# A change to a kernel

A Trainium2 kernel in Tile. Each change is traced through the code before it is run; then its result is given, and at the end why.

## The inputs

From the reference program:

~~~python
D_MODEL = 2048
BATCH = 1
SEQ = 256
DEPTH = 1
PLE_DIM = 256
N_HEADS = 16
HEAD_DIM = 128
D_ATTN = N_HEADS * HEAD_DIM
D_RNN = ((4 * D_MODEL // 3 + 255) // 256) * 256
N_RNN_BLOCKS = 16
RNN_BLOCK = D_RNN // N_RNN_BLOCKS
CONV_WIDTH = 4
LRU_C = 8.0
D_FF = ((8 * D_MODEL + 3 * 256 - 1) // (3 * 256)) * 256
Q_BLOCK = 128
EPS = 1e-6
IN_WIDTHS = (D_RNN, D_RNN, D_ATTN, D_ATTN, D_ATTN, D_MODEL, D_MODEL)
D_IN = sum(IN_WIDTHS)
IN_SPLIT_POINTS = tuple(int(v) for v in np.cumsum(IN_WIDTHS)[:-1])
kernel_name = "hybrid_rglru_stickbreaking_block"
_drawn_inputs = setup_inputs
def setup_inputs(seed: int = 0) -> dict:
    key = jax.random.key(seed)
    ks = jax.random.split(key, 24)
    f32 = jnp.float32
    def nrm(k, shape, fan_in):
        return jax.random.normal(k, shape, f32) * (fan_in ** -0.5)
    def gain(k, shape):
        return 1.0 + 0.02 * jax.random.normal(k, shape, f32)
    u = jax.random.uniform(ks[9], (DEPTH, D_RNN), f32, 0.9, 0.999)
    s = u ** (1.0 / LRU_C)
    lru_lambda = jnp.log(s) - jnp.log1p(-s)
    return {
        "x": jax.random.normal(ks[0], (BATCH, SEQ, D_MODEL), f32),
        "p": jax.random.normal(ks[1], (DEPTH, BATCH, SEQ, PLE_DIM), f32),
        "g_mix": gain(ks[2], (DEPTH, D_MODEL)),
        "w_in": nrm(ks[3], (DEPTH, D_MODEL, D_IN), D_MODEL),
        "conv_w": nrm(ks[4], (DEPTH, CONV_WIDTH, D_RNN), CONV_WIDTH),
        "conv_b": 0.02 * jax.random.normal(ks[5], (DEPTH, D_RNN), f32),
        "w_rg_a": nrm(ks[6], (DEPTH, N_RNN_BLOCKS, RNN_BLOCK, RNN_BLOCK), RNN_BLOCK),
        "b_rg_a": 0.02 * jax.random.normal(ks[7], (DEPTH, D_RNN), f32),
        "w_rg_x": nrm(ks[8], (DEPTH, N_RNN_BLOCKS, RNN_BLOCK, RNN_BLOCK), RNN_BLOCK),
        "b_rg_x": 0.02 * jax.random.normal(ks[10], (DEPTH, D_RNN), f32),
        "lru_lambda": lru_lambda,
        "q_gain": gain(ks[11], (DEPTH, HEAD_DIM)),
        "k_gain": gain(ks[12], (DEPTH, HEAD_DIM)),
        "w_rnn_out": nrm(ks[13], (DEPTH, D_RNN, D_MODEL), D_RNN),
        "w_attn_out": nrm(ks[14], (DEPTH, D_ATTN, D_MODEL), D_ATTN),
        "w_o": nrm(ks[15], (DEPTH, D_MODEL, D_MODEL), D_MODEL),
        "g_ffn": gain(ks[16], (DEPTH, D_MODEL)),
        "w_ffn_gu": nrm(ks[17], (DEPTH, D_MODEL, 2 * D_FF), D_MODEL),
        "w_ffn_down": nrm(ks[18], (DEPTH, D_FF, D_MODEL), D_FF),
        "g_ple": gain(ks[19], (DEPTH, D_MODEL)),
        "w_ple_gate": nrm(ks[20], (DEPTH, D_MODEL, D_MODEL), D_MODEL),
        "w_ple_proj": nrm(ks[21], (DEPTH, PLE_DIM, D_MODEL), PLE_DIM),
    }
def setup_inputs(seed=0):
    import zlib
    import numpy as np
    out = dict(_drawn_inputs(seed))
    spreads = {}
    factors = {'g_mix': 5.507,
     'b_rg_a': 8.0,
     'b_rg_x': 8.0,
     'q_gain': 8.0,
     'k_gain': 8.0,
     'g_ffn': 4.468,
     'g_ple': 64.0,
     'conv_b': 2.697}
    for name, (base, spread) in spreads.items():
        noise = np.random.default_rng([zlib.crc32(name.encode()), seed]).standard_normal(out[name].shape)
        drawn = base * np.exp(spread * noise) if base else spread * noise
        out[name] = __import__('jax').numpy.asarray(drawn.astype(out[name].dtype))
    for name, factor in factors.items():
        out[name] = (out[name] * factor).astype(out[name].dtype)
    return out
~~~

## The kernel

This version passes the check below. Parts that the changes do not touch are left out, as marked.

~~~python
import math
from contextlib import ExitStack, contextmanager, nullcontext
import concourse.bass as bass
import concourse.tile as tile
from concourse import mybir
from concourse._compat import with_exitstack
F32 = mybir.dt.float32
F32R = mybir.dt.float32r
AF = mybir.ActivationFunctionType
ALU = mybir.AluOpType
P = 128
S = 256
D = 2048
DR = 2816
DA = 2048
DFF = 5632
PLE = 256
NB = 16
RB = DR // NB
HD = 128
EPS = 1e-6
KD = D // P
KR = DR // P
NPR = KR // 2
NPD = KD // 2
NHP = 8
FQ = [16, 16, 12]
FQ0 = [0, 16, 32]
NG = 11
A1, A2, A3, A4 = [("S", i, 2) for i in (1, 2, 3, 4)]
B1, B2, B3, B4 = [("S", i, 3) for i in (1, 2, 3, 4)]
FIRST3 = ["11", A1, 6, "T1", A2, 7, "T2", "21", "22", A3, "T3", 8, A4, 9, "T4", 10, 11, 12, 13, 14, 15]
EVEN3 = ["11", A1, 6, "T1", A2, 7, "21", 8, "T2", 9, "22", A3, 10, "T3", 11, A4, 12, "T4", 13, 14, 15]
EVEN4 = ["11", A1, 8, B1, "T1", 9, A2, B2, 10, "21", "T2", 11, "22", A3, 12, B3, "T3", 13, A4, B4, 14, "T4", 15]
LONG = ["11", 8, A1, 9, B1, "T1", 10, A2, 11, B2, "T2", 12, "21", 13, "22", A3, 14, B3, "T3", 15, A4, 16, B4, 17, "T4",
        18, 19, 20, 21]
TWELVE = [("S", 1, 0), ("S", 1, 1), 4, ("S", 2, 0), 5, ("S", 2, 1), 6, ("S", 3, 0), 7, ("S", 3, 1), 8, ("S", 4, 0), 9,
          ("S", 4, 1), 10, 11]
TWO = (0, 1)
FOUR = ("gu", "v", "ro", "qk")
LAST_GROUP = ("pg", 1)
W_BUFS = 4
RAW_AHEAD = 12.0
SUMS_AHEAD = 2
JOINS_AT = (0.0, 1.3, 2.7, 4.0)
TURNED_AT = {"first": (5, 7, 9, 11), "twelve": (4, 6, 8, 10), "even": (9, 11, 13, 15)}
NEG = -1e30
def pairs_of(name):
    if name[:2] == "dn":
        q = int(name[2])
        return [FQ0[q] // 2 + i for i in range(3 if FQ[q] == 16 else 2)]
    return (0, 1, 2, 3) if name in FOUR else (0, 1, 2)
def is_sum(x):
    return isinstance(x, str) or isinstance(x, tuple) and x[0] == "S"
def products(x, two=TWO):
    if isinstance(x, int):
        return [("2", (x, 0), None, 0), ("4", (x, 1), None, 0), ("3", (x, 0), None, 1), ("8", (x, 1), None, 1)]
    bank = {"11": "B", "T1": "5", "T2": "B", "T3": "B", "21": "2", "22": "3", "T4": "4"}
    if isinstance(x, str):
        return [(bank[x], x, p, c) for c, p in enumerate(two)]
    k = {1: ("11", "21"), 2: ("T1", "T2"), 3: ("22", "T3"), 4: ("T4",)}[x[1]]
    return [(bank[y], y, x[2], c) for c, y in enumerate(k)]
C_XR, C_GR, C_Q, C_K, C_V, C_GTR, C_GTA = 0, 22, 44, 60, 76, 92, 108
PC_CW, PC_CB, PC_BA, PC_BX, PC_LAM = 0, 88, 110, 132, 154
PC_GM, PC_GF, PC_GP, PC_QG, PC_KG = 176, 192, 208, 224, 225
NPC = 226
ATT_AT = (2, 7, 11)
ATT_FROM = (-1, 6, 14, 21, 29, 36, 43, 51)
TURN_AT = (None, None, 10, 12, 26, 30, 42, 49)
def rg_k_tiles(j):
    b0 = (P * j) // RB
    b1 = (P * j + P - 1) // RB
    k0 = (RB * b0) // P
    k1 = (RB * (b1 + 1) - 1) // P
    return list(range(k0, k1 + 1))
GATE_R_AT = {9: 2, 10: 3}
def plan():
    out = []
    def dense(w, m, ks, tag=0, nt=2):
        out.append(((w, m, tag), [(w, k, m + e) for k in ks for e in range(nt)]))
    def proj(c0, p):
        dense("in", c0 + 2 * p, range(KD))
    def gates(p):
        t = []
        for w in ("rga", "rgx"):
            for e in range(2):
                t += [(w, k, 2 * p + e) for k in rg_k_tiles(2 * p + e)]
        if len(t) <= 16:
            out.append((("rg", p), t))
        else:
            h = len(t) // 2
            out.append((("rg", p), t[:h]))
            out.append((("rg2", p), t[h:]))
    def block(c0, b):
        out.append((("blk", c0, b), [("in", k, c0 + 4 * b + e) for k in range(KD) for e in range(4)]))
    def tokens(name, g, w, cols, slots):
        for x in slots:
            if isinstance(x, int):
                t = [(w, x, m) for c in cols for m in c]
            elif x[0] == "x":
                t = [("pp", k, m) for k in range(2) for m in cols[x[1]]]
            elif isinstance(x, tuple):
                p = 2 * x[2]
                t = {1: [(p, 0), (p + 1, 0)], 2: [(p + 1, 1), (p, 1)]}.get(x[1], [])
                t = [(w, k, m) for k, c in t for m in cols[c]]
            elif x in ("T2", "T3", "T4"):
                t = []
            else:
                r, c = {"11": (0, 0), "21": (1, 0), "22": (1, 1), "T1": (0, 1)}[x]
                t = [(w, 2 * p + r, m) for p in pairs_of(name)[:2] for m in cols[c]]
            out.append((("tok", name, g, x), t))
    for stage, g, w, c0, c1, slots in HEAD:
        tokens(stage, g, w, [list(range(c, c + 4)) for c in (c0, c1)], slots)
    proj(C_XR, 0)
    proj(C_XR, 1)
    for p in range(NPR):
        proj(C_GR, p)
        if p + 2 < NPR:
            proj(C_XR, p + 2)
        gates(p)
        if p in GATE_R_AT:
            block(C_GTR, GATE_R_AT[p])
    for stage, g, w, c0, c1, slots in TAIL:
        if w is None:
            block(c0, g)
            continue
        tokens(stage, g, w, [list(range(c, c + 4)) for c in (c0, c1)], slots)
    return out
def tail():
    def wide(name, w, slots, c=0):
        return [(name, g, w, c + 8 * g, c + 8 * g + 4, slots[g]) for g in range(2)]
    def blocks(*cs):
        return [("blk", b, None, c, None, None) for c, b in cs]
    def gu(*gs):
        return [("gu", g, "gu", 4 * g, 44 + 4 * g, EVEN4 if g else FIRST3) for g in gs]
    def dn(q):
        k, p = FQ0[q], FQ0[q] // 2
        slots = [x + k if isinstance(x, int) else (*x[:2], x[2] + p) if isinstance(x, tuple) else x
                 for x in (EVEN3 if FQ[q] == 16 else TWELVE)]
        return wide(f"dn{q}", "dn", [slots] * 2)
    x = [("x", 0), ("x", 1)]
    return (wide("ro", "ro", [LONG] * 2) + wide("v", "in", [EVEN4] * 2, C_V)
            + [("qk", b, "in", C_Q + 4 * b, C_K + 4 * b, EVEN4) for b in range(2)]
            + blocks(*[(c, b) for b in (2, 3) for c in (C_Q, C_K)], *[(C_GTA, b) for b in range(4)])
            + wide("ao", "ao", [EVEN3] * 2) + wide("wo", "wo", [FIRST3, EVEN3]) + gu(0, 1, 2, 3) + dn(0) + gu(4, 5, 6, 7) + dn(1)
            + gu(8, 9, 10) + dn(2)
            + wide("pg", "pg", [FIRST3[:-4] + x + FIRST3[-4:]] * 2))
HEAD = [("gtr", 0, "in", C_GTR, C_GTR + 4, list(range(KD)))]
TAIL = tail()
PLAN = plan()
def cuts_of(i, nt):
    if i < 2:
        return [0, 4, 8]
    n = max(1, -(-nt // 8))
    return [round(nt * j / n) for j in range(n + 1)]
CHUNKS = []
OFFS = []
LAST = []
WTOT = 0
for _i, (_k, _t) in enumerate(PLAN):
    _c = cuts_of(_i, len(_t))
    for _a, _b in zip(_c[:-1], _c[1:]):
        CHUNKS.append((_i, _a, _b))
        OFFS.append(WTOT)
        WTOT += P * P * (_b - _a)
    LAST.append(len(CHUNKS))
CHUNK_OF = {PLAN[c[0]][0][1:]: j for j, c in enumerate(CHUNKS) if PLAN[c[0]][0][0] == "tok"}
def dma_order():
    t, took = [0.0], []
    for i, a, b in CHUNKS:
        k = PLAN[i][0]
        t.append(t[-1] + (0.68 * len(products(k[3])) if k[0] == "tok" and is_sum(k[3]) else 0.34 * (b - a)))
    plain, begin = [], {}
    for j, (i, _, _) in enumerate(CHUNKS):
        k = PLAN[i][0]
        if k[0] == "tok" and is_sum(k[3]):
            first = min(j, CHUNK_OF[(*k[1:3], "T2")]) if k[3] == "22" else j
            begin[j] = t[max(0, first - 6)] - RAW_AHEAD
        else:
            begin[j] = t[max(0, plain[-W_BUFS] - 4)] if len(plain) >= W_BUFS else 0.0
            plain.append(j)
    order = sorted(range(len(CHUNKS)), key=lambda j: begin[j])
    at = {j: n for n, j in enumerate(order)}
    upto, m = [0], 0
    for j in range(len(CHUNKS)):
        m = max(m, at[j] + 1)
        upto.append(m)
    return order, upto
DMA_ORDER, DMA_UPTO = dma_order()
HALVES = (1, 3)
SPLIT_BY_HALVES = (4,)
class Stream:
    def __init__(self, tc, w, p32, phl, quad, ahead_dma, ahead_split):
        self.tc, self.nc, self.w, self.quad = tc, tc.nc, w, quad
        self.p32, self.phl = p32, phl
        self.ad, self.asp = ahead_dma, ahead_split
        self.n_dma = self.n_sum = self.n_split = self.pos = 0
        self.last = None
        self.raw, self.sums, self.of, self.parts, self.after = {}, {}, {}, {}, {}
    def dma_to(self, n):
        n = DMA_UPTO[min(n, len(CHUNKS))]
        while self.n_dma < n:
            j = DMA_ORDER[self.n_dma]
            i, a, b = CHUNKS[j]
            c = P * (b - a)
            mode = PLAN[i][0][3] if PLAN[i][0][0] == "tok" else 0
            if is_sum(mode):
                if c:
                    t = self.quad()
                    self.raw[PLAN[i][0][1:]] = t
            else:
                if j in HALVES:
                    t = self.raw[j - 1][1][:, 512:]
                    self.raw[j] = t, None
                else:
                    t = self.p32.tile([P, 1024], F32, tag="w32", name=f"w32_{j}")
                    self.raw[j] = t, t
            if c:
                src = self.w[OFFS[j]:OFFS[j] + P * c].rearrange("(p c) -> p c", p=P)
                with self.tc.issue_after(self.last.ins) if self.last else nullcontext():
                    d = self.last = self.nc.sync.dma_start(t[:, :c], src)
            self.n_dma += 1
            if j in self.after:
                with self.tc.issue_after(d.ins):
                    self.after.pop(j)()
    def summed(self, key):
        *at, mode = key
        r = self.raw
        add = lambda o, a, b: self.nc.vector.tensor_tensor(o, a, b, ALU.add)
        g = lambda m: (*at, m)
        if isinstance(mode, tuple):
            _, i, p = mode
            if i == 2:
                y = r[g(("Y", p))] = self.quad()
                a, b = r.pop(g(("S", 1, p))), r[key]
                add(y[:, :512], a[:, :512], b[:, 512:])
                add(y[:, 512:], y[:, :512], b[:, :512])
                self.joins(b, 512, g(("S", 2, p)), 0)
                return y, 1024
            if i == 3:
                return r.pop(g(("S", 2, p))), 1024
            if i == 4:
                return r.pop(g(("Y", p)))[:, 512:], 512
            return r[key], 1024
        if mode in ("21", "22"):
            return r.pop(key), 1024
        if mode == "11":
            return r[key], 1024
        if mode == "T1":
            t, o = r[g("R")], r[g("12")] = r.pop(g("11")), r.pop(key)
            add(t, t, o)
            self.joins(o, 0, g("22"), 0)
            return t, 1024
        if mode == "T3":
            return r.pop(g("12")), 1024
        if mode == "T4":
            return r.pop(g("R")), 1024
        t = r[g("R")]
        self.dma_to(CHUNK_OF[g("22")] + 1)
        add(t, t, r[g("22")])
        return t, 1024
    def joins(self, t, c, key, a):
        j = CHUNK_OF[key]
        src = self.w[OFFS[j]:OFFS[j] + P * 1024].rearrange("(p c) -> p c", p=P)
        self.nc.gpsimd.dma_start(t[:, c:], src[:, a:a + 1024 - c], accum_op=ALU.add)
    def sum_to(self, n):
        n = min(n, len(CHUNKS))
        self.dma_to(n)
        while self.n_sum < n:
            j = self.n_sum
            k = PLAN[CHUNKS[j][0]][0]
            if k[0] == "tok" and is_sum(k[3]):
                m = k[3]
                b = {"T1": "11", "T2": "T1", "T4": "T2"}.get(m) if isinstance(m, str) else (
                    ("S", 2, m[2]) if m[1] == 4 else None)
                if b is not None and self.of[b] >= self.n_split:
                    return
                self.of[m] = j
                self.sums[j] = self.summed(k[1:])
            self.n_sum += 1
    def split_to(self, n):
        n = min(n, len(CHUNKS))
        while self.n_split < n:
            self.sum_to(self.n_split + 1)
            j = self.n_split
            i, a, b = CHUNKS[j]
            mode = PLAN[i][0][3] if PLAN[i][0][0] == "tok" else 0
            if is_sum(mode):
                t, c = self.sums.pop(j)
            else:
                t, c = self.raw.pop(j)[0], P * (b - a)
            o = 512 * (j in HALVES)
            if not o:
                hi = self.hi = self.phl.tile([P, 1024], F32R, tag="whi", name=f"whi_{j}")
                lo = self.lo = self.phl.tile([P, 1024], F32R, tag="wlo", name=f"wlo_{j}")
            else:
                hi, lo = self.hi, self.lo
            h, l = hi[:, o:o + c], lo[:, o:o + c]
            w = 512 if j in SPLIT_BY_HALVES else c
            for e in range(0, c, w):
                q = slice(e, e + w)
                self.hi_ins = self.nc.scalar.activation(h[:, q], t[:, q], AF.Copy)
                self.lo_ins = self.nc.vector.tensor_tensor(l[:, q], t[:, q], h[:, q].bitcast(F32), ALU.subtract)
            res = self.parts.setdefault(i, [])
            for x in range(c // P):
                s = slice(o + x * P, o + (x + 1) * P)
                res.append((hi[:, s], lo[:, s], hi, lo, o + x * P))
            self.n_split += 1
            g = lambda m: (*PLAN[i][0][1:3], m)
            if mode == "T2":
                self.joins(self.raw[g("R")], 0, g("21"), 0)
            elif isinstance(mode, tuple) and mode[:2] == ("S", 2):
                self.joins(self.raw[g(("Y", mode[2]))], 512, g(("S", 1, mode[2])), 512)
    def need(self, j):
        self.split_to(j + 1)
        self.dma_to(j + 1 + self.asp + self.ad)
        self.split_to(j + 1 + self.asp)
        self.sum_to(j + 1 + self.asp + SUMS_AHEAD)
    def take(self, key):
        i = self.pos
        assert PLAN[i][0] == key, (PLAN[i][0], key)
        self.pos += 1
        return Block(self, i)
class Block:
    def __init__(self, stream, i):
        self.st, self.first, self.n = stream, LAST[i - 1] if i else 0, len(PLAN[i][1])
        self.cuts = [max(CHUNKS[j][2], 1) for j in range(self.first, LAST[i])]
        self.i = i
        self.done = 0
    def columns(self, c):
        return self[4 * c] if len(self.cuts) > 1 else self.st.parts[self.i][4 * c] if self.done else (
            self[0], self.st.parts[self.i][4 * c])[1]
    def chunk(self, c):
        a = self.cuts[c - 1] if c else 0
        return [(x, self[x]) for x in range(a, self.cuts[c])]
    def __getitem__(self, n):
        while self.done == 0 or self.cuts[self.done - 1] <= n:
            self.st.need(self.first + self.done)
            self.done += 1
        return self.st.parts[self.i][n]
@with_exitstack
def tile_hybrid_block(ctx: ExitStack, tc: tile.TileContext, xT: bass.AP, x: bass.AP, pT: bass.AP,
                      prm: bass.AP, w: bass.AP, out: bass.AP):
    nc = tc.nc
    cst = ctx.enter_context(tc.tile_pool(name="cst", bufs=1))
    p32 = ctx.enter_context(tc.tile_pool(name="p32", bufs=W_BUFS))
    phl = ctx.enter_context(tc.tile_pool(name="phl", bufs=5))
    act = ctx.enter_context(tc.tile_pool(name="act", bufs=1))
    stat = ctx.enter_context(tc.tile_pool(name="stat", bufs=2))
    pps = ctx.enter_context(tc.tile_pool(name="pps", bufs=8, space=bass.MemoryType.PSUM))
    NT = {"Q": (31, 1024), "H": (18, 512)}
    cnt = [0]
    def tl(tag, dt=F32):
        cnt[0] += 1
        tag = "H" if tag in "CT" else "Q"
        n, c = NT[tag]
        return act.tile([P, c], dt, tag=tag, name=f"{tag}_{cnt[0]}", bufs=n)
    def psum():
        cnt[0] += 1
        return pps.tile([P, 512], F32, tag="ps", name=f"ps_{cnt[0]}")
    def f32(ap):
        return ap.bitcast(F32)
    def tt(o, a, b, op):
        nc.vector.tensor_tensor(o, a, b, op)
    def stt(o, a, s, b, op0, op1):
        nc.vector.scalar_tensor_tensor(o, a, s, b, op0, op1)
    def actv(o, i, f, **kw):
        nc.scalar.activation(o, i, f, **kw)
    S_ = Stream(tc, w, p32, phl, lambda: tl("X"), 4, 4)
    def load_x(t, i):
        nc.sync.dma_start(t, xT[:, 2 * i:2 * i + 2, :].rearrange("p k s -> p (k s)"))
    gm_sb = cst.tile([P, KD], F32, tag="gm", name="gm_sb")
    nc.scalar.dma_start(gm_sb, prm[:, PC_GM:PC_GM + KD])
    nc.scalar.preload_act_table_set("natural_log_exp_and_others")
    prm_sb = cst.tile([P, NPC], F32, tag="prm", name="prm_sb")
    xt = []
    def next_x():
        t = tl("C")
        load_x(t, len(xt))
        xt.append(t)
    t0 = tl("C")
    xt.append(t0)
    nc.sync.dma_start(t0[:, :256], xT[:, 0, :])
    S_.dma_to(1)
    S_.after = {2 * i + 1: next_x for i in range(1, NPD)}
    S_.dma_to(2)
    nc.sync.dma_start(t0[:, 256:], xT[:, 1, :])
    S_.after[12] = lambda: nc.sync.dma_start(prm_sb, prm)
    S_.dma_to(5)
    def pc(base, j):
        return prm_sb[:, base + j:base + j + 1]
    blank = tl("T", F32R)
    m = nc.vector.memset(blank.bitcast(F32), 0.0)
    warm = psum()
    for i in range(8):
        nc.tensor.matmul(warm, blank[:, :P], blank, start=True, stop=True)
    ones_r = cst.tile([P, P], F32R, tag="onesr", name="ones_r")
    ones = f32(ones_r)
    with tc.issue_after(m.ins):
        nc.vector.memset(ones, 1.0)
    eps_t = cst.tile([P, 1], F32, tag="eps", name="eps_t")
    nc.vector.memset(eps_t, EPS)
    one_t = cst.tile([P, 1], F32, tag="one", name="one_t")
    nc.vector.memset(one_t, 1.0)
    zero_t = cst.tile([P, 1], F32, tag="zero", name="zero_t")
    nc.vector.memset(zero_t, 0.0)
    tmp = tl("T")
    later_r = cst.tile([P, P], F32R, tag="laterr", name="later_r")
    nc.gpsimd.affine_select(tmp[:, :P], ones, [[-1, P]], ALU.is_gt, 0.0, base=0, channel_multiplier=1)
    nc.vector.tensor_copy(later_r, tmp[:, :P])
    zt = tl("T")
    nc.vector.memset(zt[:, :256], 0.0)
    negt = cst.tile([P, 256], F32, tag="neg", name="negt")
    neg = negt.rearrange("p (h q) -> p h q", h=2)
    nc.gpsimd.affine_select(neg, zt[:, :256].rearrange("p (h q) -> p h q", h=2),
                            [[0, 2], [1, P]], ALU.is_gt, NEG, base=0, channel_multiplier=-1)
    ident = cst.tile([P, P], F32, tag="ident", name="ident")
    nc.gpsimd.affine_select(ident, ones, [[-1, P]], ALU.is_equal, 0.0, base=0, channel_multiplier=1)
    def rsqrt_mean(o, ps, n):
        actv(o, ps, AF.Ln, scale=1.0 / n, bias=eps_t)
        actv(o, o, AF.Exp, scale=-0.5)
    rstd = cst.tile([P, 256], F32, tag="rstd", name="rstd")
    def parts(t):
        v = t.rearrange("p (e x s) -> p e x s", e=2, x=2)
        return v[:, :, 0, :], v[:, :, 1, :]
    def pair(t):
        return t.rearrange("p (e s) -> p e s", e=2)
    def split(src, tag):
        t = tl(tag, F32R)
        hi, lo = parts(t)
        actv(hi, pair(src), AF.Copy)
        tt(lo, pair(src), f32(hi), ALU.subtract)
        return t
    def rhs(pairs, k):
        o = (k % 2) * 512
        return pairs[k // 2][:, o:o + 512]
    def mm(ps, wt, x, first, last):
        wide = lambda: nc.tensor.matmul(ps, wt[0], x, start=first, stop=last)
        low = lambda: nc.tensor.matmul(ps[:, :256], wt[1], x[:, :256], start=False, stop=False)
        if first:
            wide()
            low()
        else:
            low()
            wide()
    def mm3(o, wt, xh, xl, start, stop):
        nc.tensor.matmul(o, wt[0], xh, start=start, stop=False)
        nc.tensor.matmul(o, wt[0], xl, start=False, stop=False)
        nc.tensor.matmul(o, wt[1], xh, start=False, stop=stop)
    def evac(o, ps):
        actv(o, ps[:, 256:], AF.Copy)
        tt(o, ps[:, :256], o, ALU.add)
    def dense(key, xs, nt=2, mid=None, pre=None):
        pss = [psum() for _ in range(nt)]
        b = S_.take(key)
        n = b.n // nt
        nc_ = len(b.cuts)
        def wide(x, wt):
            k, e = divmod(x, nt)
            nc.tensor.matmul(pss[e], wt[0], rhs(xs, k), start=(k == 0), stop=(k == n - 1))
        def low(x, wt):
            k, e = divmod(x, nt)
            nc.tensor.matmul(pss[e][:, :256], wt[1], rhs(xs, k)[:, :256], start=False, stop=False)
        for c in range(nc_):
            if pre is not None:
                pre()
            if c == nc_ // 2 and mid is not None:
                mid()
            tiles = b.chunk(c)
            for f in ((low, wide) if c % 2 or c == nc_ - 1 else (wide, low)):
                for x, wt in tiles:
                    f(x, wt)
        return pss
    def dense_sum(key, xs, tag, mid=None, post=None):
        t = tl(tag)
        pss = dense(key, xs, 2, mid)
        if post is not None:
            post()
        for e in range(2):
            evac(t[:, e * 256:e * 256 + 256], pss[e])
        return t
    def in_keys(c0, p):
        return ("in", c0 + 2 * p, 0)
    def norm_parts(x1, acc, first, gain, tag, sq=True):
        t = tl(tag, F32R)
        hi, lo = parts(t)
        for e in range(2):
            s = slice(e * 256, e * 256 + 256)
            g = gain[:, e:e + 1]
            actv(hi[:, e, :], x1[:, s], AF.Identity, scale=g)
            stt(lo[:, e, :], x1[:, s], g, f32(hi[:, e, :]), ALU.mult, ALU.subtract)
        if sq:
            norm_sq(x1, acc, first)
        return t
    def norm_sq(x1, acc, first):
        if first:
            actv(acc, x1, AF.Square)
        else:
            q = tl("T")
            actv(q, x1, AF.Square)
            tt(acc, acc, q, ALU.add)
    def norm_end(acc, r):
        pn = psum()
        for e in range(2):
            nc.tensor.matmul(pn[:, :256], ones, acc[:, e * 256:e * 256 + 256], start=(e == 0),
                             stop=(e == 1))
        rsqrt_mean(r, pn[:, :256], D)
    def scaled(t, r):
        for e in range(2):
            s = slice(e * 256, e * 256 + 256)
            tt(t[:, s], t[:, s], r, ALU.mult)
    pend, todo, deferred = [], [], []
    def later_on(at, f, first=True, tied=True):
        todo.append((at, f, first, tied))
    def run_todo(t):
        due = [x for x in todo if x[0] <= t]
        todo[:] = [x for x in todo if x[0] > t]
        for _, f, _, tied in due:
            with behind_splits() if tied else nullcontext():
                f()
    def tok(pairs, k, t):
        x = rhs(pairs, k)
        return x[:, t * P:t * P + P], x[:, 256 + t * P:384 + t * P]
    def prod(ps, x, wh, wl, start=False, stop=False, goes_on=False):
        nc.tensor.matmul(ps, x[0], wh, start=start, stop=False, skip_group_check=goes_on)
        nc.tensor.matmul(ps, x[0], wl, start=False, stop=False, skip_group_check=goes_on)
        return nc.tensor.matmul(ps, x[1], wh, start=False, stop=stop, skip_group_check=goes_on)
    def half_sums(h, defer=False):
        a11, a21, a12, a22 = (h[:, c * P:c * P + P] for c in range(4))
        q = tl("T")
        s1, s2, s3, s4 = (q[:, c * P:c * P + P] for c in range(4))
        tt(s1, a21, a22, ALU.subtract)
        tt(s2, s1, a11, ALU.subtract)
        tt(s3, a11, a21, ALU.subtract)
        tt(s4, a12, s2, ALU.add)
        t = tl("X", F32R)
        def in_parts():
            actv(t[:, :512], q, AF.Copy)
            tt(t[:, 512:], q, f32(t[:, :512]), ALU.subtract)
        if defer:
            deferred.append(in_parts)
        else:
            in_parts()
        return [(t[:, c * P:c * P + P], t[:, 512 + c * P:640 + c * P]) for c in range(4)]
    cA = cst.tile([P, KR], F32, tag="cA", name="cA")
    cT = cst.tile([P, KR], F32, tag="cT", name="cT")
    def decay_scales():
        lam = prm_sb[:, PC_LAM:PC_LAM + KR]
        sc = [cst.tile([P, KR], F32, tag=f"sc{i}", name=f"sc{i}") for i in range(4)]
# ... lines 550 to 558 left out
        stt(sc[2], sc[2], 1.0, sc[0], ALU.add, ALU.mult)
        nc.vector.tensor_scalar(sc[3], lam, -1.0, 0.0, ALU.mult, ALU.max)
        stt(sc[3], sc[2], 2.0, sc[3], ALU.mult, ALU.add)
        nc.vector.tensor_scalar(cA, sc[3], -8.0, None, ALU.mult)
# ... lines 563 to 565 left out
    def next_xg():
        i = len(xg)
        if i < NPD:
            xg.append(norm_parts(xt[i], None, False, gm_sb[:, 2 * i:2 * i + 2], "A", False))
    for i in range(2):
        with tc.issue_after(m.ins):
            next_xg()
        S_.split_to(2 * i + 2)
    rstd_tok = cst.tile([P, 2], F32, tag="rstdt", name="rstd_tok")
    def x_scales():
        norm_end(acc0, rstd)
        ps = psum()
        for t in range(2):
            nc.tensor.transpose(ps[:, t * P:t * P + P], rstd[:, t * P:t * P + P], ident)
            actv(rstd_tok[:, t:t + 1], ps[:, t * P:t * P + 1], AF.Copy)
    def group(at, pairs, sums, after=None, also=()):
        name, g = at
        slots = [x for n, y, _, _, _, sl in HEAD + TAIL if (n, y) == at for x in sl
                 if isinstance(x, int) or is_sum(x)]
        turned_at = TURNED_AT["twelve" if len(slots) == len(TWELVE) else
                              "first" if slots[2] == 6 and slots[8] == "22" else "even"]
        seq = [(n, q, 0, 512) for n, x in enumerate(slots) for q in products(x, pairs_of(name)[:2])]
        if at == LAST_GROUP:
            k = len(slots) - 4
            rest = [q for q in seq if q[0] >= k]
            seq = [q for q in seq if q[0] < k] + [q for b in "243" for q in rest if q[1][0] == b]
            seq += [(n, (b + f, *q), e, e + 256) for e, f in ((0, "a"), (256, "b")) for n, (b, *q), _, _ in rest
                    if b == "8"]
        first, last = {}, {}
        for i, (_, (b, y, _, _), e, _) in enumerate(seq):
            first.setdefault(b, i)
            last[b, e] = i
            if y in ("11", "T1", "T2", "T3"):
                last[y] = i
        banks, tile_, got = {}, {}, {}
        begin = [0.0]
        for x in slots:
            begin.append(begin[-1] + 0.68 * len(products(x)))
        turns = list(turned_at)
        for i, (n, (b, y, p, c), e0, e1) in enumerate(seq):
            if n not in got:
                if n in also:
                    also[n]()
                run_todo(begin[n])
                while deferred:
                    with behind_splits():
                        deferred.pop(0)()
                if pend and turns and n >= turns[0] and not any(x[2] for x in todo):
                    turns.pop(0)
                    with tc.issue_after(mm_.ins):
                        pend.pop(0)()
                got[n] = S_.take(("tok", name, g, slots[n]))
            if b not in banks:
                banks[b] = psum()
# ... lines 620 to 622 left out
            else:
                o = {"11": tok(pairs, 2 * p, 0), "21": tok(pairs, 2 * p + 1, 0), "22": sums[p][3],
                     "T1": sums[p][0], "T2": sums[p][1], "T3": sums[p][2],
                     "T4": tok(pairs, 2 * p + 1, 1)}[y]
            _, _, hi, lo, w0 = got[n].columns(c)
            s = slice(w0 + e0, w0 + e1)
            mm_ = prod(ps[:, e0:e1], o, hi[:, s], lo[:, s], i == first[b], i in (last[b, e0], last.get(y)),
                 b == "B")
            if y in ("11", "T1", "T2", "T3") and i == last[y]:
                t = tile_[y] = tl("T")
                with tc.issue_after(S_.hi_ins.ins):
                    actv(t, ps, AF.Copy)
                if y == "T3":
                    with tc.issue_after(S_.lo_ins.ins):
                        tt(tile_["T2"], tile_["T1"], tile_["T2"], ALU.subtract)
                        tt(tile_["T1"], tile_["T1"], t, ALU.subtract)
                    if after is not None:
                        after(tile_, begin[n])
        run_todo(1e9)
        tile_["ends"] = [banks[b] for b in ("8a", "8b") if b in banks]
        return [banks[b] for b in "2438"], tile_
    xc, xcs, gel, y, gtr, ysum, xsum = {}, {}, {}, [], [], {}, {}
    def sums(pss, tag="T"):
        t = tl(tag)
        for e in range(2):
            evac(t[:, e * 256:e * 256 + 256], pss[e])
        return t
    def from_x(c0, p, tag, mid=None, post=None, scale=True):
        t = dense_sum(in_keys(c0, p), xg, tag, mid, post)
        if scale:
            scaled(t, rstd)
        return t
# ... lines 655 to 667 left out
    def rnn_g(p):
        g = from_x(C_GR, p, "T")
        gel[p] = g
        return nc.scalar.activation(g, g, AF.Gelu_apprx_tanh)
    def rnn_gates(p):
        i = S_.pos
        wts = S_.take(("rg", p))
        wts = [wts[x] for x in range(wts.n)]
        if PLAN[i + 1][0] == ("rg2", p):
            w2 = S_.take(("rg2", p))
            wts += [w2[x] for x in range(w2.n)]
        n = 0
        pss = []
        for _ in range(2):
            ps = psum()
            for e in range(2):
                ks = rg_k_tiles(2 * p + e)
                for x, k in enumerate(ks):
                    t = rhs(xcs, k)
                    mm3(ps[:, e * 256:e * 256 + 256], wts[n], t[:, :256], t[:, 256:], x == 0,
                        x == len(ks) - 1)
                    n += 1
            pss.append(ps)
# ... lines 691 to 702 left out
        for e in range(2):
            s = slice(e * 256, e * 256 + 256)
            actv(r[:, s], r[:, s], AF.Tanh, scale=cT[:, 2 * p + e:2 * p + e + 1])
        nc.vector.tensor_scalar(r, r, -1.0, 1e-30, ALU.mult, ALU.max)
        yield
        actv(r, r, AF.Sqrt)
# ... lines 709 to 716 left out
        y.append(split(r, "B"))
        if p in pairs_of("ro"):
            ysum[p] = half_sums(r)
    def block(c0, b, step=None):
        pss = [psum() for _ in range(2)]
        wt = S_.take(("blk", c0, b))
        for k in range(KD):
            if step is not None and k % 2 == 0:
                step()
            _, _, hi, lo, o = wt[4 * k]
            for t, ps in enumerate(pss):
                prod(ps, tok(xg, k, t), hi[:, o:o + 512], lo[:, o:o + 512], k == 0, k == KD - 1)
        return pss
    def rs_x(t):
        return rstd_tok[:, t:t + 1]
    def sigmoids(pss, tag):
        ts = [tl(tag) for _ in range(2)]
        for t, ps in enumerate(pss):
            actv(ts[t], ps, AF.Sigmoid, scale=rs_x(t))
        return ts
    @contextmanager
    def behind_splits():
        with tc.issue_after(S_.hi_ins.ins), tc.issue_after(S_.lo_ins.ins):
            yield
    def later(f):
        def run():
            with behind_splits():
                f()
        return run
    def squares_x(i):
        return later(lambda: norm_sq(xt[i], acc0, i == 0))
    also = {max(1, 2 * i - 4): [later(next_xg)] for i in range(2, NPD)}
    for i in range(NPD):
        also.setdefault(2 * i + 1 if i < 7 else 14, []).append(squares_x(i))
    also = {n: (lambda fs: lambda: [f() for f in fs])(fs) for n, fs in also.items()}
    pss = group(("gtr", 0), xg, None, None, also)[0]
    qg = cst.tile([P, 1], F32, tag="qg", name="qg")
    nc.vector.tensor_scalar(qg, pc(PC_QG, 0), 1.0 / math.sqrt(HD), None, ALU.mult)
    def scaled_gates():
        x_scales()
        for b in range(2):
            gtr.append([tl("C") for _ in range(2)])
            for t in range(2):
                actv(gtr[b][t], pss[2 * b + t], AF.Sigmoid, scale=rs_x(t))
# ... lines 761 to 775 left out
        def step():
            if count[0] in (0, 2, 4, 5):
                with behind_splits(), tc.issue_after(gelu.ins):
                    next(parts_, None)
            count[0] += 1
# ... lines 781 to 785 left out
    def whole(at, pairs, sums, also=(), tied=True):
        qs_, t = group(at, pairs, sums, None, also)
        cs = [t[y] for y in ("11", "T3", "T2", "T1")]
        for a, c, q in zip(JOINS_AT, cs, qs_):
            later_on(a if tied else 0.0, (lambda c, q: lambda: tt(c, q, c, ALU.add))(c, q), True, tied)
        return cs
    def parts_sums(pairs, sums, p):
        h = tl("T")
        hi, lo = parts(pairs[p])
        tt(pair(h), f32(hi), f32(lo), ALU.add)
        sums[p] = half_sums(h)
    def last_gate():
        with behind_splits():
            gtr.append(sigmoids(pend_gtr, "C"))
    def next_table():
        with behind_splits():
            nc.scalar.preload_act_table_set("natural_log_exp_and_others")
    n = len(LONG)
    for g in range(2):
        also = {n - 4 + i: (lambda p: lambda: parts_sums(xg, xsum, p))(p) for i, p in enumerate(pairs_of("v"))} if g else {
            8: last_gate, 12: next_table}
        for i, c in enumerate(whole(("ro", g), y, ysum, also)):
            o = gtr[2 * g + i // 2][i % 2]
            later_on(8 + 2.7 * i, (lambda o, c: lambda: tt(o, c, o, ALU.mult))(o, c))
    mix_r = gtr
    vs, vc = [], []
    def next_v():
        c, r = vc.pop(0), rs_x(len(vs) % 2)
        v = tl("B", F32R)
        actv(v[:, :512], c, AF.Identity, scale=r)
        stt(v[:, 512:], c, r, f32(v[:, :512]), ALU.mult, ALU.subtract)
        vs.append(v)
# ... lines 818 to 824 left out
    def head_norms(c0, b, pss, outs=None):
        ss = stat.tile([P, 16], F32, tag="ss", name=f"ss_{c0}_{b}")
# ... lines 827 to 839 left out
    def turn_heads(c0, hp, gain):
        ps = psum()
        b, o = hp // 2, hp % 2 * 256
        for e in range(2):
            for t in range(2):
                nc.tensor.transpose(ps[:, e * 256 + t * P:e * 256 + t * P + P],
                                    heads[c0][b, t][:, o + e * P:o + e * P + P], ident)
        r = tl("X", F32R)
        hi, lo = parts(r)
        actv(hi, pair(ps), AF.Identity, scale=gain)
        stt(lo, pair(ps), gain, f32(hi), ALU.mult, ALU.subtract)
        return r
    def att_t(hp):
        ks[hp] = turn_heads(C_K, hp, pc(PC_KG, 0))
        qs[hp] = turn_heads(C_Q, hp, qg)
    def z3(dt):
        return tl("X", dt)[:, :768]
    def halves(ps1):
        return ps1.rearrange("p (h q) -> p h q", h=2)[:, :, P:]
    def part1(t):
        return t[:, 512:].rearrange("p (h q) -> p h q", h=2)
    def att_z(hp):
        qt, kt_ = qs.pop(hp), ks.pop(hp)
        pss = []
        for kt in range(2):
# ... lines 865 to 873 left out
            pss.append(ps)
        zz = [(pss[0], lambda t: t[:, :512]), (halves(pss[1]), part1)]
        e_, nk = z3(F32), z3(F32)
        for zp, v in zz:
# ... lines 878 to 880 left out
        for zp, v in zz:
            stt(v(nk), zp, 0.0, v(e_), ALU.max, ALU.add)
        nh, nl = z3(F32R), z3(F32R)
        actv(nh, nk, AF.Copy)
# ... lines 885 to 921 left out
    at = {}
# ... lines 923 to 928 left out
    for i, p in enumerate(pairs_of("ao")):
        at.setdefault(61 + i, []).append((lambda p: parts_sums(ost, osum, p), p))
    slot = [0]
    def step():
        run_todo(2.7 * slot[0])
        for f, hp in at.pop(slot[0], ()):
            f(hp)
        slot[0] += 1
    for b in range(2):
        cs = whole(("qk", b), xg, xsum, {17: lambda: att_t(0), 19: lambda: att_t(1)} if b else {
            3 + 2 * i: next_v for i in range(4)})
        for a, c0, c in ((5.4, C_Q, cs[:2]), (8.1, C_K, cs[2:])):
            later_on(a, (lambda c0, b, c: lambda: head_norms(c0, b, c, c))(c0, b, c))
    for b in (2, 3):
        for c0 in (C_Q, C_K):
# ... lines 944 to 973 left out
            def join(o=o, c=gta[2 * g + i // 2][i % 2], m=mix_r[2 * g + i // 2][i % 2]):
                tt(c, o, c, ALU.mult)
                tt(c, c, m, ALU.add)
# ... lines 977 to 979 left out
    ssq = [cst.tile([P, 8], F32, tag=f"ssq{i}", name=f"ssq{i}") for i in range(2)]
    def onto_x1(g):
        def run(tiles, at):
            for n, c in enumerate(("11", "T3", "T2", "T1")):
                o = x1[n % 2][2 * g + n // 2]
                later_on(at + 1.3 + 2.7 * n, (lambda o, t: lambda: tt(o, o, t, ALU.add))(o, tiles[c]), False)
        return run
    def ends_x1(pss, g, i):
        for n, ps in enumerate(pss):
            t, b = n % 2, 2 * g + n // 2
            later_on(max(0.0, JOINS_AT[n] - 1.3), (lambda o, ps: lambda: tt(o, ps, o, ALU.add))(x1[t][b], ps), True, n > 1)
            if i is not None:
                later_on(6.8 + 2.7 * n, (lambda t, b: lambda: squares(i, t, b))(t, b), False)
    def squares(i, t, b):
        q = tl("T")
        actv(q, x1[t][b], AF.Square, accum_out=ssq[i][:, 2 * b + t:2 * b + t + 1])
    def token_scales(i, r):
        v = ssq[i]
        with behind_splits():
            tt(v[:, :4], v[:, :4], v[:, 4:], ALU.add)
            tt(v[:, :2], v[:, :2], v[:, 2:4], ALU.add)
            rsqrt_mean(r, v[:, :2], D)
    def turned(p):
        ps = psum()
        for e in range(2):
            b, c = divmod((2 * p + e) * P, 512)
            for t in range(2):
                o = e * 256 + t * P
                nc.tensor.transpose(ps[:, o:o + P], x1[t][b][:, c:c + P], ident)
        return ps
    def next_h(hs, sums, p, gcol):
        def run():
            ps = turned(p)
            g = prm_sb[:, gcol + 2 * p:gcol + 2 * p + 2]
            if p in pairs_of("gu" if hs is hg else "pg"):
                h = tl("T")
                for e in range(2):
                    s = slice(e * 256, e * 256 + 256)
                    actv(h[:, s], ps[:, s], AF.Identity, scale=g[:, e:e + 1])
                hs.append(split(h, "B"))
                sums[p] = half_sums(h, True)
            else:
                hs.append(norm_parts(ps, None, False, g, "B", False))
        return run
    hg, hsum = [], {}
    rs1 = cst.tile([P, 2], F32, tag="rs1", name="rs1")
    rs2 = cst.tile([P, 2], F32, tag="rs2", name="rs2")
# ... lines 1027 to 1035 left out
    summed = [p for q in range(3) for p in pairs_of(f"dn{q}")]
    def gu(g):
        also = {13: lambda: token_scales(0, rs1)} if g == 0 else {}
        c11, c21, c12, c22 = whole(("gu", g), hg, hsum, also)
        def gated(c, s_, t):
            def run():
                actv(s_, s_, AF.Silu, scale=rs1[:, t:t + 1])
                stt(c, c, rs1[:, t:t + 1], s_, ALU.mult, ALU.mult)
            return run
# ... lines 1045 to 1064 left out
    def down(q, g):
        ends_x1(group((f"dn{q}", g), acts, asum, onto_x1(g))[0], g, 1 if q == 2 else None)
        if q == 2:
            for p in range(4 * g, 4 * g + 4):
                pend.append(next_h(h3, sum3, p, PC_GP))
# ... lines 1070 to 1072 left out
    for name, g, _, _, _, _ in TAIL:
        if name == "gu":
            gu(g)
        elif name[:2] == "dn":
            down(int(name[2]), g)
    pts = [split(pt, "X")]
    pp = []
    def embedded(g):
        def run():
            for b in range(2):
                w_ = S_.take(("tok", "pg", g, ("x", b)))[0]
                for t in range(2):
                    ps = psum()
                    for k in range(2):
                        s = slice(k * 512, k * 512 + 512)
                        prod(ps, tok(pts, k, t), w_[2][:, s], w_[3][:, s], k == 0, k == 1)
                    t_ = tl("T")
                    actv(t_, ps, AF.Copy)
                    pp.append(t_)
        return run
    for g in range(2):
        qs_, t_ = group(("pg", g), h3, sum3, also={len(FIRST3) - 4: embedded(g)} | (
            {} if g else {13: lambda: token_scales(1, rs2)}))
        for n, (q, c) in enumerate(zip(qs_, ("11", "T3", "T2", "T1"))):
            t, b, c, ps = n % 2, 2 * g + n // 2, t_[c], pp.pop(0)
            def finish(s=slice(0, 512), t=t, b=b, o=c, ps=ps):
                actv(o[:, s], o[:, s], AF.Sigmoid, scale=rs2[:, t:t + 1])
                tt(o[:, s], ps[:, s], o[:, s], ALU.mult)
                tt(o[:, s], o[:, s], x1[t][b][:, s], ALU.add)
                nc.sync.dma_start(out[t * P:t * P + P, b * 512 + s.start:b * 512 + s.stop], o[:, s])
            if g == 0:
                later_on(JOINS_AT[n], (lambda c, q: lambda: tt(c, q, c, ALU.add))(c, q))
                later_on(6.8 + 2.7 * n, finish)
                continue
# ... lines 1107 to 1109 left out
            for i, ps_ in enumerate(t_["ends"] if n == 3 else []):
                s = slice(256 * i, 256 * i + 256)
                tt(c[:, s], ps_[:, s], c[:, s], ALU.add)
                finish(s)
    assert S_.pos == len(PLAN) and not todo and not pend and not deferred
def _pack_weights(np, mats):
    blocks = []
    for j, a, e in CHUNKS:
        tiles = PLAN[j][1][a:e]
        b = np.empty((P, len(tiles), P), np.float32)
        for i, (wn, k, m) in enumerate(tiles):
            b[:, i, :] = mats[wn][k * P:(k + 1) * P, m * P:(m + 1) * P]
        blocks.append(b.reshape(-1))
    return np.concatenate(blocks)
def kernel(x, p, g_mix, w_in, conv_w, conv_b, w_rg_a, b_rg_a, w_rg_x, b_rg_x, lru_lambda,
# ... lines 1125 to 1130 left out
    def arr(a):
        return np.asarray(a)
    def block_diag(wb):
        wb = arr(wb)[0]
        full = np.zeros((DR, DR), np.float32)
        for n in range(NB):
            full[n * RB:(n + 1) * RB, n * RB:(n + 1) * RB] = wb[n]
        return full
    mats = {"in": arr(w_in)[0], "rga": block_diag(w_rg_a), "rgx": block_diag(w_rg_x),
            "ro": arr(w_rnn_out)[0], "ao": arr(w_attn_out)[0], "wo": arr(w_o)[0],
            "gu": arr(w_ffn_gu)[0], "dn": arr(w_ffn_down)[0], "pg": arr(w_ple_gate)[0],
            "pp": arr(w_ple_proj)[0]}
    def cols(v):
        return arr(v).reshape(-1, P).T
# ... lines 1145 to 1148 left out
    def feat_major(a, kt):
        return np.ascontiguousarray(a.T.reshape(kt, P, S).transpose(1, 0, 2))
# ... lines 1151 to 1155 left out
    for name, a in ins:
        arrays[f"in_{name}_dram"] = a
        args.append(nc.dram_tensor(f"in_{name}_dram", a.shape, mybir.dt.from_np(a.dtype),
                                   kind="ExternalInput").ap())
    args.append(nc.dram_tensor("out_0_dram", (S, D), F32, kind="ExternalOutput").ap())
# ... lines 1161 to 1166 left out
~~~

## The check

Each version is built for the chip and then run in the instruction-level simulator with its race detector on. The run must end, and the outputs must be finite and agree with the reference within bounds. A version can fail by a data race, a semaphore race, a deadlock, NaN or inf, wrong values, a read of memory that it has not written, or a refusal by the build. The simulator fills memory that was never written with NaN and refuses most reads of bytes that still belong to an earlier tile. Tile gives a tile its slot at its first write; tiles of one tag take their slots in the order in which the code first writes them, while other ready work may be reordered; a deadlock over slots is found when the kernel is built. The race detector takes semaphore waits and drains, with what follows from them, as order. Queue order serves between TensorE's matmuls and transposes, except in the row-tile case below; on another engine it does not order a compute instruction's write after an earlier compute instruction's read, whatever the distance. It also counts as data races, when nothing orders them, two engines on one PSUM bank and 32-partition quadrant, reads included; two matmuls from different row tiles of one tiling mode into one bank and quadrant; and two Pool instructions in which different Q7 cores both read or both write the same 16 partitions, the cores being counted from each operand's start partition. A wait on an engine's compute instruction covers its earlier compute instructions. Most reads of SBUF or PSUM bytes last written under another tensor's name are refused, padding included.

## Change 1, to the kernel above

~~~diff
--- before.py
+++ after.py
@@ -39,7 +39,8 @@
 TWO = (0, 1)
 FOUR = ("gu", "v", "ro", "qk")
 LAST_GROUP = ("pg", 1)
-W_BUFS = 4
+W_BUFS = 3
+SPLIT_BUFS = 6
 RAW_AHEAD = 12.0
 SUMS_AHEAD = 2
 JOINS_AT = (0.0, 1.3, 2.7, 4.0)
@@ -175,9 +176,9 @@
         k = PLAN[i][0]
         if k[0] == "tok" and is_sum(k[3]):
             first = min(j, CHUNK_OF[(*k[1:3], "T2")]) if k[3] == "22" else j
-            begin[j] = t[max(0, first - 6)] - RAW_AHEAD
+            begin[j] = t[max(0, first - SPLIT_BUFS - 1)] - RAW_AHEAD
         else:
-            begin[j] = t[max(0, plain[-W_BUFS] - 4)] if len(plain) >= W_BUFS else 0.0
+            begin[j] = t[max(0, plain[-W_BUFS] - SPLIT_BUFS + 1)] if len(plain) >= W_BUFS else 0.0
             plain.append(j)
     order = sorted(range(len(CHUNKS)), key=lambda j: begin[j])
     at = {j: n for n, j in enumerate(order)}
@@ -344,11 +345,11 @@
     nc = tc.nc
     cst = ctx.enter_context(tc.tile_pool(name="cst", bufs=1))
     p32 = ctx.enter_context(tc.tile_pool(name="p32", bufs=W_BUFS))
-    phl = ctx.enter_context(tc.tile_pool(name="phl", bufs=5))
+    phl = ctx.enter_context(tc.tile_pool(name="phl", bufs=SPLIT_BUFS))
     act = ctx.enter_context(tc.tile_pool(name="act", bufs=1))
     stat = ctx.enter_context(tc.tile_pool(name="stat", bufs=2))
     pps = ctx.enter_context(tc.tile_pool(name="pps", bufs=8, space=bass.MemoryType.PSUM))
-    NT = {"Q": (31, 1024), "H": (18, 512)}
+    NT = {"Q": (30, 1024), "H": (18, 512)}
     cnt = [0]
     def tl(tag, dt=F32):
         cnt[0] += 1
@@ -366,7 +367,7 @@
         nc.vector.scalar_tensor_tensor(o, a, s, b, op0, op1)
     def actv(o, i, f, **kw):
         nc.scalar.activation(o, i, f, **kw)
-    S_ = Stream(tc, w, p32, phl, lambda: tl("X"), 4, 4)
+    S_ = Stream(tc, w, p32, phl, lambda: tl("X"), 4, SPLIT_BUFS - 1)
     def load_x(t, i):
         nc.sync.dma_start(t, xT[:, 2 * i:2 * i + 2, :].rearrange("p k s -> p (k s)"))
     gm_sb = cst.tile([P, KD], F32, tag="gm", name="gm_sb")
~~~

### Trace

1. The hunks, in order.
- `W_BUFS` goes 4 to 3: pool p32, tag w32, and the plain-chunk term of `dma_order`. `SPLIT_BUFS = 6` is new.
- `begin` for sum chunks reads `t[first-7]` (was -6). For plain chunks it reads `t[plain[-3]-5]` (was `plain[-4]-4`).
- phl has 6 buffers for each of whi and wlo (was 5).
- Tag Q has 30 slots of 1024 fp32 (was 31). H stays at 18.
- `Stream(..., 4, SPLIT_BUFS - 1)`: `asp` goes 4 to 5, so DMA, split and sum lookahead each grow by one chunk.

2. Space in bytes per partition. w32 falls by 4096, whi and wlo each rise by 4096, and Q falls by 4096. The net is -4096 + 8192 - 4096 = 0, so the total is exactly that of the version that passes. Space is closed.

3. Is every half-chunk DMA still traced while its partner tile is in `raw`? Chunks 0 to 3 are halves. With three buffers, `begin` for j = 3, 4, 5 uses `plain[-3]` = 0, 1, 2, all clamped to t[0] = 0. Chunks 6 to 8 are clamped too, and the stable sort keeps the order. `S_.dma_to(5)` runs before any split, so `self.raw[j - 1][1][:, 512:]` finds tiles 0 and 2. Chunks 0, 2 and 4 take the three w32 slots. This closes.

4. Can the head deadlock over w32 or whi? At slot n, after need(n+1), splits are traced through chunk n+6. That chunk takes the whi slot of chunk n, whose matmuls need only activations for k = n-2. x tile i = (n+4)/2 is loaded behind chunk 2i+1 = n+5, before chunk n+6 on the queue. Its `next_xg` comes at n = max(1, 2i-4) and is used at slot 2i. Nothing waits backwards.

5. Does a plain DMA that waits for a w32 slot hold back a raw it depends on? Plain chunk c waits for the split of y = `plain[-3]`, and its begin is t[y-5]. Sums two chunks past y need a raw whose begin is at most t[y+2-7]-12 = t[y-5]-12, which sorts earlier. The constants follow each other, so this closes as well.

6. Are the in-place sums still behind the splits that read the old values? `sum_to` returns when `self.of[b] >= self.n_split`, which holds T1 behind the split of 11, T2 behind T1, T4 behind T2 and S4 behind S2. The deeper lookahead meets the same gate. The accumulating DMAs in `joins` are traced after the split of T2 or S2. No order is lost.

7. Q has lost a slot. What holds Q during `("ro", 0)`? `tag = "H" if tag in "CT" else "Q"`, so tags A, B and X all use it.
- `xg`: 8 tiles from `norm_parts(..., "A", False)`. They are read later by `block(c0, b)` and by the qk groups.
- `y`: 11 tiles from `y.append(split(r, "B"))`, NPR = 11. `whole(("ro", g), y, ysum, also)` runs for g = 0 and again for g = 1.
- `ysum`: `if p in pairs_of("ro")` gives p = 0 to 3, and `half_sums` takes `tl("X", F32R)` for each, so 4 tiles. Group 1 reads them too.
That is 8 + 11 + 4 = 23 held through all of group 0. 30 - 23 leaves 7 (31 left 8).

8. What must the weight stream hold at once in LONG? Slots: 0 "11", 2 A1, 4 B1, 5 T1, 7 A2, 9 B2, 10 T2, 12 "21", 14 "22", 15 A3, 17 B3, 18 T3, 20 A4, 22 B4, 24 T4. A, B = ("S", i, 2), ("S", i, 3). T2, T3, T4 and the S3 and S4 entries bring no tiles. Consider the moment when chunk 12 ("21") is being split:
- R, the tile of 11, summed in place: held until T4 (`r.pop(g("R"))`, slot 24).
- The tile "12", loaded as T1: held until T3 (`r.pop(g("12"))`, slot 18).
- A2's raw: returned by mode 3 (`r.pop(g(("S", 2, p)))`), held until slot 15.
- B2's raw: held until slot 17.
- Y of pair 2: `y = r[g(("Y", p))] = self.quad()`, held until A4 takes `[:, 512:]`, slot 20.
- Y of pair 3: held until B4, slot 22.
- "22": loaded before T2 through `self.dma_to(CHUNK_OF[g("22")] + 1)`, read by `add(t, t, r[g("22")])`, and split at slot 14.
- "21" itself.
That is eight tiles with A1 and B1 already gone.

9. Could one of the eight leave earlier? T2's sum (chunk 10) needs "22" loaded, and the later `raw.pop` of the same tile is split at chunk 14. `split_to` traces chunks in order, so that split is behind the split of 12. The matmuls of slot 12 also precede those of slots 14 to 24. A split of "22" hoisted ahead would need its whi slot out of first-write order, which the tag forbids. R, "12", both S2 raws and both Y tiles have their last reads in splits 15 to 24, which are behind split 12 by the same whi order. None can leave.

10. Could one of the 23 leave? In group 1, y[4] is last read by slots 1 and 3 (k = 8, 9) and frees a slot in time, so group 1 gets through. In group 0 the same tile is still owed to group 1, whose slots come after all of group 0 in `PLAN`. All 23 stay.

11. Following the shortage: when "21" (or an equal late tile such as the Y of pair 3, depending on trace order) needs its first write, the seven remaining slots belong to tiles whose releases wait for splits of chunk 14 or later. Those splits wait for chunk 12's, and that waits for the DMA of "21". If the Y of pair 3 is the one stuck, B1 waits on it as well, since `add(y[:, :512], a[:, :512], ...)` is B1's last read. Either way the cycle closes on itself. With 31 slots, 23 + 8 fits exactly. The left-out lines of `rnn_conv` and `rnn_gates` could only add Q holders, never remove those counted.

12. Forecast. The demand of 31 Q tiles at once in `("ro", 0)` depends on no schedule, while the tag now offers 30. The split and order constants were carried over consistently and show no race or wrong value. The slot cycle should be met first, when the kernel is built: a deadlock over slots of tag Q.

Verdict before the run: it deadlocks (chance of passing: 4 in 100).

### Result

The version deadlocked.

~~~text
DeadlockException: Deadlock detected!
Tile Q_220_4037 (needed by I-4038, InstTensorTensor from kernel.py::230) is waiting for a slot of tag 'Q' of pool 'act' (bufs=30); all of that tag's slots are held by Q_110_1941, Q_112_1949, Q_126_2234, Q_140_2495, Q_154_2780, Q_168_3065, Q_17_196, Q_182_3350, Q_193_3618, Q_199_3704, Q_19_229, Q_208_3871, Q_209_3913, Q_210_3932, Q_211_3953, Q_213_3992, Q_214_3998, Q_219_4028, Q_22_275, Q_25_321, Q_27_365, Q_29_409, Q_62_1062, Q_64_1070, Q_78_1355, Q_80_1363, Q_8_125, Q_94_1648, Q_96_1656, Q_9_136.
If the tiles on a line above must be live at the same time, raise bufs= for their tag or give some of them another tag.
  line 1162, in kernel: with _tile.TileContext(nc, schedule_with_timeline_sim=True) as tc:
~~~

## Trying a fix

Steps 7 to 11 found this. `Q_220_4037`, needed by an `InstTensorTensor`, is the Y of pair 3, step 11's alternative. The 30 listed holders are step 7's 23 plus seven stream tiles. The repair restores slot 31, paid from p32, while the DMA order stays.

~~~diff
--- before.py
+++ after.py
@@ -40,5 +40,5 @@
 FOUR = ("gu", "v", "ro", "qk")
 LAST_GROUP = ("pg", 1)
-W_BUFS = 3
+W_BUFS = 2
 SPLIT_BUFS = 6
 RAW_AHEAD = 12.0
@@ -179,5 +179,5 @@
             begin[j] = t[max(0, first - SPLIT_BUFS - 1)] - RAW_AHEAD
         else:
-            begin[j] = t[max(0, plain[-W_BUFS] - SPLIT_BUFS + 1)] if len(plain) >= W_BUFS else 0.0
+            begin[j] = t[max(0, plain[-W_BUFS - 1] - SPLIT_BUFS + 1)] if len(plain) > W_BUFS else 0.0
             plain.append(j)
     order = sorted(range(len(CHUNKS)), key=lambda j: begin[j])
@@ -350,5 +350,5 @@
     stat = ctx.enter_context(tc.tile_pool(name="stat", bufs=2))
     pps = ctx.enter_context(tc.tile_pool(name="pps", bufs=8, space=bass.MemoryType.PSUM))
-    NT = {"Q": (30, 1024), "H": (18, 512)}
+    NT = {"Q": (31, 1024), "H": (18, 512)}
     cnt = [0]
     def tl(tag, dt=F32):
~~~

With 31 slots the Y of pair 3 is written, B1 leaves, and "21" follows. Space is unchanged: Q gains 4096 bytes, w32 loses 4096. `plain[-W_BUFS - 1]` still means three back, so "21" does not move ahead of that Y. The new risk is a plain DMA waiting for a split only two plain chunks back; the 12 units of `RAW_AHEAD` keep the raws it needs ahead. Later groups with the deeper lookahead remain less certain. Chance of passing: 70 in 100.

The patched version passed the check.

The run confirms that slot 31, with the failing version's DMA order kept, lets the build finish and the results agree; the patched version was not run on a chip. The shortage is cured, with no order added between the sums. Six split buffers stay; given up are the third w32 buffer, so a plain load waits on a later split, and the Q saving. No run tested the unchanged `begin` separately.

## Why change 1 failed

The rule is the check's slot rule: a tile takes its slot at its first write, and a sum written to a fresh tile needs one while its inputs still hold theirs. `add(y[:, :512], a[:, :512], b[:, 512:])` is such a write, the first to the tile that `self.quad()` returned, and B1 cannot leave before it. Before the change `NT = {"Q": (31, 1024)...` covered the 23 held tiles and eight stream tiles with nothing to spare.

On a chip. The build stops while the instructions are being ordered, so no program exists and nothing reaches a chip.

The trace in hindsight. Steps 7, 8 and 10 decided it: 23 tiles stay through group 0 and the stream wants eight, against 30. Step 11 puts "21" first and the Y of pair 3 second; only the second fits. "21" is first written by a DMA, while the message names a TensorTensor, and the load of "21" sorts behind that sum in the code's order. Step 8 counts a later moment; at this one B1 is still there and "21" is not yet, which leaves the count at eight. Step 6 is false in "traced after the split of T2 or S2": two of the four `joins` calls stand in `summed`, at the sums of T1 and S2.

To carry over. When a change takes a slot from a shared tag, add the long-lived holders to the streaming tiles at each first write in the fullest group, including sum tiles written before their inputs are released, and compare with the new count. A shortage is a deadlock only where no holder can leave until that write is done.
